# Hybrid layer: causal and memory attention, gMLP, output projection, layer norm

A Trainium2 kernel in Tile, and a series of changes to it. Each change is traced through the code, then its result is given.

The kernel streams weight pieces by DMA in the order of `STREAM`, splits each into a high and a low F32R part, and multiplies them on the tensor engine against split activations, accumulating in PSUM; the first K block of the first piece is multiplied unsplit, as F32. Projections feed memory attention, causal attention with rotary positions, and a gMLP branch; attention steps are queued with `after` and issued by `pump` between matmuls. The gated results land in `yX`, which the five blocks of `OUT_COLS` project back into `hX` together with the scaled residual. `finish` then normalizes each 128-row half piece by piece, the first piece on the scalar and GPSIMD engines and the others on the vector engine, and stores it. Tracked accesses to tiles give the semaphore waits between engines, and pools with a fixed number of buffers per tag give the slots.

## The inputs

The reference program's inputs, by name, type and shape:

~~~text
x: float32 [1, 256, 2048]
mem: float32 [1, 256, 2048]
positions: int32 [1, 256]
w_in: float32 [1, 2048, 6656]
w_mem_kv: float32 [1, 2048, 1024]
gmlp_ln_g: float32 [1, 512]
gmlp_ln_b: float32 [1, 512]
gmlp_w_s: float32 [1, 4, 128, 128]
gmlp_b_s: float32 [1, 4, 128]
w_out: float32 [1, 2048, 2048]
ln_g: float32 [1, 2048]
ln_b: float32 [1, 2048]
~~~

## The kernel

This version passes the check below.

~~~python
import math
from contextlib import ExitStack
import concourse.bass as bass
import concourse.tile as tile
from concourse import mybir
from concourse.masks import make_identity
from concourse._compat import with_exitstack
F32 = mybir.dt.float32
F32R = mybir.dt.float32r
I32 = mybir.dt.int32
BF16 = mybir.dt.bfloat16
AF = mybir.ActivationFunctionType
ALU = mybir.AluOpType
AX = mybir.AxisListType
P = 128
S = 256
D = 2048
KT = D // P
NT = S // P
HD = 128
NW = 512
ROPE_THETA = 10000.0
LN_EPS = 1e-5
ALPHA = 2.0 ** 0.25
SCALE = HD ** -0.5
NEG = -1e30
GELU_C = math.sqrt(2.0 / math.pi)
GELU_A = 0.044715
MAGIC = 1.5 * 2.0 ** 23
PI_F = 3.1415925
Q_MO, K_MO, V_MO, G_MO, U_GM, V_GM, G_GM, Q_ME, G_ME = 0, 8, 16, 24, 32, 36, 40, 44, 48
STREAM = [("N", "mem", 4 * P, NW)] + [("T", "mem", b) for b in range(4)]
STREAM += [("T", "in", Q_ME + b) for b in range(4)] + [("T", "in", G_ME + b) for b in range(4)]
for _g in range(2):
    STREAM.append(("N", "in", (V_MO + 4 * _g) * P, NW))
    for _h in range(4 * _g, 4 * _g + 4):
        STREAM += [("T", "in", K_MO + _h), ("T", "in", Q_MO + _h), ("T", "in", G_MO + _h)]
STREAM.append(("N", "in", V_GM * P, NW))
STREAM += [("T", "in", U_GM + b) for b in range(4)] + [("T", "in", G_GM + b) for b in range(4)]
OUT_ORDER = [0, 1, 2, 3, 4, 5, 6, 7, 12, 13, 14, 15, 8, 9, 10, 11]
OUT_COLS = [(0, 512), (512, 512), (1024, 512), (1536, 256), (1792, 256)]
STREAM += [("N", "out", c, w) for c, w in OUT_COLS]
FINISH = [(0, 512), (512, 512), (1024, 512), (1536, 256), (1792, 256)]
PIECE = 1024
LEAD = 3
N_WARM = 7
def pieces_of(item):
    width = P if item[0] == "T" else item[3]
    kts = PIECE // width
    return KT // kts, kts, width
def _two_pi_parts():
    parts, rest = [], 2.0 * math.pi
    for bits in (9, 9, 9, 9):
        ulp = 2.0 ** (math.floor(math.log2(rest)) - bits + 1)
        c = math.floor(rest / ulp) * ulp
        parts.append(c)
        rest -= c
    parts.append(rest)
    return parts
@with_exitstack
def hymba_layer(ctx: ExitStack, tc: tile.TileContext, xT, memT, x, pos, inv_freq, w, wsT, b_s,
                gln_g, gln_b, ln_g, ln_b, out):
    nc = tc.nc
    def pool(name, bufs, space=None):
        kw = {"space": space} if space is not None else {}
        return ctx.enter_context(tc.tile_pool(name=name, bufs=bufs, **kw))
    const = pool("const", 1)
    big = pool("big", 1)
    wp = pool("wp", 1)
    act = pool("act", 2)
    work = pool("work", 2)
    ps_acc = pool("ps_acc", 4, bass.MemoryType.PSUM)
    ps_side = pool("ps_side", 4, bass.MemoryType.PSUM)
    def f32(ap):
        return ap.bitcast(F32)
    def bcast(v, n):
        return bass.AP(tensor=v.tensor, offset=v.offset, ap=[[0, P], [1, n]])
    def split(hi, lo, src):
        nc.scalar.activation(hi, src, AF.Copy)
        nc.vector.tensor_tensor(out=lo, in0=src, in1=f32(hi), op=ALU.subtract)
    def mm3(o, a, b, start, stop):
        nc.tensor.matmul(o, a[0], b[0], start=start, stop=False)
        nc.tensor.matmul(o, a[0], b[1], start=False, stop=False)
        nc.tensor.matmul(o, a[1], b[0], start=False, stop=stop)
    zero = const.tile([P, NW], BF16, name="zero")
    nc.vector.memset(zero, 0.0)
    idle = ps_side.tile([P, NW], F32, tag="side", name="idle")
    for _ in range(N_WARM):
        nc.tensor.matmul(idle, zero[:, :P], zero, start=True, stop=True)
    pieces = []
    for i, item in enumerate(STREAM):
        n, kts, width = pieces_of(item)
        for j in range(n):
            pieces.append((i, j, kts, width))
    first_piece = {}
    for n, (i, j, _, _) in enumerate(pieces):
        if j == 0:
            first_piece[i] = n
    ready, first = {}, {}
    def load_piece(n):
        if n >= len(pieces) or n in ready:
            return
        i, j, kts, width = pieces[n]
        raw = wp.tile([P, kts, width], F32, tag="wraw", name="wraw", bufs=6)
        hi = wp.tile([P, kts, width], F32R, tag="whi", name="whi", bufs=LEAD + 1)
        lo = wp.tile([P, kts, width], F32R, tag="wlo", name="wlo", bufs=LEAD + 1)
        src = w[n].rearrange("p (k n) -> p k n", k=kts)
        if n == 0:
            a = wp.tile([P, S], F32, tag="araw", name="araw0", bufs=3)
            nc.sync.dma_start(a, memT[:, 0, :])
            for c in range(0, width, S):
                nc.sync.dma_start(raw[:, 0, c:c + S], src[:, 0, c:c + S])
            first.update(a=a, w=raw[:, 0, :])
            load_act(memT, memX, 1, 1)
            nc.sync.dma_start(raw[:, 1, :], src[:, 1, :])
            split(hi[:, 1, :], lo[:, 1, :], raw[:, 1, :])
        else:
            nc.sync.dma_start(raw, src)
            split(hi, lo, raw)
        if n == 1:
            split(memX[:, 0, 0, :], memX[:, 0, 1, :], first["a"])
        if 0 < n < first_piece[1]:
            load_act(memT, memX, kts * n, kts)
        ready[n] = (hi, lo)
    memX = big.tile([P, KT, 2, S], F32R, tag="mem", name="memX")
    xX = big.tile([P, KT, 2, S], F32R, tag="x", name="xX")
    def load_act(src, dst, k0, n):
        raw = wp.tile([P, 2, S], F32, tag="araw", name="araw", bufs=3)
        nc.sync.dma_start(raw[:, :n, :], src[:, k0:k0 + n, :])
        split(dst[:, k0:k0 + n, 0, :], dst[:, k0:k0 + n, 1, :], raw[:, :n, :])
    slots, clock = {}, [0]
    def after(n, fn):
        slots.setdefault(clock[0] + n, []).append(fn)
    def pump():
        for fn in slots.pop(clock[0], []):
            fn()
        clock[0] += 1
    item = [0]
    def next_pieces(hook=None):
        i = item[0]
        item[0] += 1
        n, kts, width = pieces_of(STREAM[i])
        for j in range(n):
            for m in range(LEAD + 1):
                load_piece(first_piece[i] + j + m)
            if hook is not None:
                hook(j)
            yield j, kts, ready.pop(first_piece[i] + j)
    def proj_t(X, hook=None):
        assert STREAM[item[0]][0] == "T"
        acc = ps_acc.tile([P, 2, S], F32, tag="acc", name="acc")
        flat = acc.rearrange("p a s -> p (a s)")
        for j, kts, (hi, lo) in next_pieces(hook):
            for m in range(kts):
                k = j * kts + m
                nc.tensor.matmul(flat, hi[:, m, :], X[:, k].rearrange("p a s -> p (a s)"), start=k == 0, stop=False)
                nc.tensor.matmul(acc[:, 0, :], lo[:, m, :], X[:, k, 0, :], start=False, stop=k == KT - 1)
                if m % 4 == 3:
                    pump()
        part = work.tile([P, S], F32, tag="part", name="part")
        nc.scalar.activation(part, acc[:, 1, :], AF.Copy)
        r = work.tile([P, S], F32, tag="projT", name="projT")
        nc.vector.tensor_tensor(out=r, in0=acc[:, 0, :], in1=part, op=ALU.add)
        return r
    def proj_n(X, order=range(KT), hook=None, apart=False):
        assert STREAM[item[0]][0] == "N"
        width = STREAM[item[0]][3]
        acc = [ps_acc.tile([P, width], F32, tag="acc", name="acc") for _ in range(NT)]
        def tile_of(t, j, kts, hi, lo):
            for m in range(kts):
                k = order[j * kts + m]
                tk = slice(t * P, (t + 1) * P)
                mm3(acc[t], (X[:, k, 0, tk], X[:, k, 1, tk]), (hi[:, m, :], lo[:, m, :]),
                    j + m == 0, j * kts + m == KT - 1)
        held = []
        for j, kts, (hi, lo) in next_pieces(hook):
            held.append((j, kts, hi, lo))
            if apart:
                tile_of(0, j, kts, hi, lo)
                continue
            for m in range(kts):
                k = order[j * kts + m]
                if X is memX and k == 0:
                    for c in range(0, width, S):
                        for t in range(NT):
                            nc.tensor.matmul(acc[t][:, c:c + S], first["a"][:, t * P:(t + 1) * P],
                                             first["w"][:, c:c + S], start=c == 0, stop=False)
                    continue
                for t in range(NT):
                    tk = slice(t * P, (t + 1) * P)
                    mm3(acc[t], (X[:, k, 0, tk], X[:, k, 1, tk]), (hi[:, m, :], lo[:, m, :]),
                        j + m == 0, j * kts + m == KT - 1)
                pump()
        if apart:
            yield acc[0]
            for h in held:
                tile_of(1, *h)
            yield acc[1]
        else:
            yield from acc
    ident = const.tile([P, P], F32, name="ident")
    make_identity(nc, ident)
    causal = const.tile([P, 3, P], F32, name="causal")
    nc.gpsimd.memset(causal, 0.0)
    for b in (0, 2):
        nc.gpsimd.affine_select(out=causal[:, b, :], in_=causal[:, b, :], compare_op=ALU.is_ge, fill=NEG / SCALE,
                                base=0, pattern=[[-1, P]], channel_multiplier=1)
    cosT = const.tile([P, S], F32, name="cosT")
    sinT = const.tile([P, S], F32, name="sinT")
    def rotary():
        posi = work.tile([P, S], I32, tag="y", name="posi")
        nc.sync.dma_start(posi, bcast(pos, S))
        invf = const.tile([P, 1], F32, name="invf")
        nc.sync.dma_start(invf, inv_freq)
        a = work.tile([P, S], F32, tag="ropes", name="ang")
        m = work.tile([P, S], F32, tag="part", name="angm")
        n = work.tile([P, S], F32, tag="part", name="angn")
        r = work.tile([P, S], F32, tag="projT", name="angr")
        c = _two_pi_parts()
        big_c = [v * 2.0 ** 14 for v in c]
        def less(dst, src, mult, const_):
            nc.vector.scalar_tensor_tensor(out=dst, in0=mult, scalar=-const_, in1=src, op0=ALU.mult, op1=ALU.add)
        def near(dst, src, per):
            nc.vector.tensor_scalar(out=dst, in0=src, scalar1=1.0 / per, scalar2=MAGIC, op0=ALU.mult, op1=ALU.add)
            nc.vector.tensor_scalar(out=dst, in0=dst, scalar1=-MAGIC, scalar2=None, op0=ALU.add)
        nc.vector.tensor_copy(a, posi)
        nc.vector.tensor_scalar(out=a, in0=a, scalar1=invf, scalar2=None, op0=ALU.mult)
        near(m, a, 2.0 * math.pi * 2.0 ** 14)
        less(a, a, m, big_c[0])
        less(a, a, m, big_c[1])
        less(r, a, m, big_c[2])
        near(n, r, 2.0 * math.pi)
        less(a, a, n, c[0])
        less(a, a, m, big_c[2])
        less(a, a, n, c[1])
        less(a, a, m, big_c[3])
        less(a, a, n, c[2])
        less(a, a, m, big_c[4])
        less(a, a, n, c[3])
        less(a, a, n, c[4])
        nc.vector.tensor_scalar(out=a, in0=a, scalar1=PI_F, scalar2=-PI_F, op0=ALU.min, op1=ALU.max)
        nc.scalar.activation(sinT, a, AF.Sin)
        nc.scalar.activation(r, a, AF.Sin, scale=0.5)
        nc.vector.tensor_tensor(out=r, in0=r, in1=r, op=ALU.mult)
        nc.vector.tensor_scalar(out=cosT, in0=r, scalar1=-2.0, scalar2=1.0, op0=ALU.mult, op1=ALU.add)
        nc.vector.tensor_scalar(out=sinT[P // 2:], in0=sinT[P // 2:], scalar1=-1.0, scalar2=None, op0=ALU.mult)
    def split_pair(src, tag, hi=0):
        t = act.tile([P, 2, S], F32R, tag=tag, name=tag, bufs=4)
        split(t[:, hi, :], t[:, 1 - hi, :], src)
        return t
    def rope(q):
        half = P // 2
        sw = work.tile([P, S], F32, tag="ropes", name="ropes")
        nc.vector.tensor_tensor(out=sw[:half], in0=q[half:], in1=sinT[half:], op=ALU.mult)
        nc.vector.tensor_tensor(out=sw[half:], in0=q[:half], in1=sinT[:half], op=ALU.mult)
        nc.vector.tensor_tensor(out=q, in0=q, in1=cosT, op=ALU.mult)
        nc.vector.tensor_tensor(out=q, in0=q, in1=sw, op=ALU.add)
        return q
    def silu2(g, tag, bufs=2):
        th = work.tile([P, S], F32, tag="ropes", name="th")
        nc.scalar.activation(th, g, AF.Tanh, scale=0.5)
        o = act.tile([P, S], F32, tag=tag, name=tag, bufs=bufs)
        nc.vector.scalar_tensor_tensor(out=o, in0=th, scalar=1.0, in1=g, op0=ALU.add, op1=ALU.mult)
        return o
    def gelu2(g, width, out_):
        sq = work.tile([P, width], F32, tag="gl", name="gl")
        nc.scalar.activation(sq, g, AF.Square)
        nc.vector.tensor_scalar(out=sq, in0=sq, scalar1=GELU_A, scalar2=1.0, op0=ALU.mult, op1=ALU.add)
        nc.vector.tensor_tensor(out=sq, in0=sq, in1=g, op=ALU.mult)
        nc.scalar.activation(sq, sq, AF.Tanh, scale=GELU_C)
        nc.vector.scalar_tensor_tensor(out=out_, in0=sq, scalar=1.0, in1=g, op0=ALU.add, op1=ALU.mult)
        return out_
    def rsqrt(dst, var, eps):
        e = work.tile([P, 2], F32, tag="rsq", name="rsq")
        nc.vector.memset(e[:, 1:2], -0.5)
        nc.vector.tensor_scalar(out=e[:, 0:1], in0=var, scalar1=eps, scalar2=None, op0=ALU.add)
        nc.gpsimd.tensor_tensor(out=dst, in0=e[:, 0:1], in1=e[:, 1:2], op=ALU.pow)
    def values(acc, tag):
        r = []
        for t in range(NT):
            v = act.tile([P, 2, NW], F32R, tag=tag, name=tag, bufs=2)
            split(v[:, 0, :], v[:, 1, :], acc[t])
            r.append(v)
        return r
    def attention(q, k, v, h, gate, et, is_causal):
        wide = [P, 2 * P] if is_causal else [2 * P, 2 * P]
        at = [0, wide[0]]
        total = sum(wide)
        hd = slice(h * P, (h + 1) * P)
        st = {}
        def scores():
            sc = ps_side.tile([P, 2 * S], F32, tag="side", name="sc")
            kl, kh = k[:, 0, :], k[:, 1, :]
            for t in range(NT):
                qh, ql = (q[:, i, t * P:(t + 1) * P] for i in range(2))
                if is_causal and t == 0:
                    nc.tensor.matmul(sc[:, :S].rearrange("p (a b) -> p a b", a=2), qh, k[:, :, :P], start=True, stop=False)
                    nc.tensor.matmul(sc[:, P:S], ql, kh[:, :P], start=False, stop=True)
                else:
                    mm3(sc[:, t * S:(t + 1) * S], (qh, ql), (kh, kl), True, True)
            if is_causal:
                src = work.tile([P, total], F32, tag="gl", name="ms")
                nc.vector.tensor_tensor(out=src, in0=sc[:, P:], in1=causal.rearrange("p a b -> p (a b)"), op=ALU.add)
                nc.vector.tensor_tensor(out=src[:, :P], in0=sc[:, :P], in1=src[:, :P], op=ALU.add)
            else:
                src = sc
            stat = work.tile([P, 3, NT], F32, tag="stat", name="stat")
            p = work.tile([P, total // P, P], F32, tag="p", name="p")
            pf = p.rearrange("p a b -> p (a b)")
            for t in range(NT):
                nc.vector.reduce_max(stat[:, 0, t:t + 1], src[:, at[t]:at[t] + wide[t]], axis=AX.X)
            nc.vector.tensor_scalar(out=stat[:, 0, :], in0=stat[:, 0, :], scalar1=-SCALE, scalar2=None, op0=ALU.mult)
            for t in range(NT):
                ts_ = slice(at[t], at[t] + wide[t])
                nc.scalar.activation(pf[:, ts_], src[:, ts_], AF.Exp, bias=stat[:, 0, t:t + 1], scale=SCALE,
                                     accum_out=stat[:, 1, t:t + 1])
            nc.vector.reciprocal(stat[:, 2, :], stat[:, 1, :])
            for t in range(NT):
                ts_ = slice(at[t], at[t] + wide[t])
                nc.vector.tensor_scalar(out=pf[:, ts_], in0=pf[:, ts_], scalar1=stat[:, 2, t:t + 1], scalar2=0.5,
                                        op0=ALU.mult, op1=ALU.mult)
            st["p"] = p
        def turn():
            tp = ps_side.tile([P, total // P, P], F32, tag="side", name="ptp")
            blocks = [(0, 0), (1, 0), (1, 1)] if is_causal else [(0, 0), (1, 0), (0, 1), (1, 1)]
            for n, (t, b) in enumerate(blocks):
                nc.tensor.transpose(tp[:, n, :], st["p"][:, at[t] // P + b, :], ident)
            pT = work.tile([P, 2, 2 * S], F32R, tag="pT", name="pT")
            split(pT[:, 0, :total], pT[:, 1, :total], tp.rearrange("p a b -> p (a b)"))
            st["pT"] = pT
        def weigh():
            pv = ps_side.tile([P, 2 * S], F32, tag="side", name="pv")
            pT = st["pT"]
            y = work.tile([P, S], F32, tag="y", name="y")
            vh, vl = ([v[b][:, i, hd] for b in range(NT)] for i in range(2))
            if is_causal:
                last = slice(S, S + P)
                mm3(pv[:, :S], (vh[0], vl[0]), (pT[:, 0, :S], pT[:, 1, :S]), True, True)
                nc.tensor.matmul(pv[:, S:].rearrange("p (a b) -> p a b", a=2), vh[1], pT[:, :, last], start=True, stop=False)
                nc.tensor.matmul(pv[:, S:S + P], vl[1], pT[:, 0, last], start=False, stop=True)
                part = work.tile([P, P], F32, tag="part", name="pvp")
                nc.vector.reduce_sum(part, pv[:, P:].rearrange("p (a b) -> p b a", a=3), axis=AX.X)
                nc.vector.tensor_tensor(out=y[:, :P], in0=pv[:, :P], in1=gate[h][:, :P], op=ALU.mult)
                nc.vector.tensor_tensor(out=y[:, P:], in0=part, in1=gate[h][:, P:], op=ALU.mult)
            else:
                for b in range(NT):
                    src = slice(b * S, (b + 1) * S)
                    mm3(pv[:, :S], (vh[b], vl[b]), (pT[:, 0, src], pT[:, 1, src]), b == 0, b == NT - 1)
                nc.vector.tensor_tensor(out=y, in0=pv[:, :S], in1=gate[h], op=ALU.mult)
            split(yX[0][:, et, 0, :], yX[0][:, et, 1, :], y)
        after(6, scores)
        after(11, turn)
        after(14, weigh)
    yX = [None]
    mv = values(list(proj_n(memX)), "mv")
    mk = []
    for h in range(4):
        def hook(j, h=h):
            load_act(xT, xX, 4 * h + 2 * j, 2)
            if h == 0 and j == 0:
                rotary()
        mk.append(split_pair(proj_t(memX, hook), "mk", 1))
    qme = [split_pair(proj_t(xX), "qme") for _ in range(4)]
    yX[0] = big.tile([P, KT, 2, S], F32R, tag="mem", name="yX")
    gme = {}
    for h in range(4):
        attention(qme[h], mk[h], mv, h, gme, 12 + h, False)
        gme[h] = silu2(proj_t(xX), "gme", 4)
    late = {}
    def load_late():
        ws = act.tile([P, 4, P], F32, tag="vg", name="ws")
        nc.sync.dma_start(ws, wsT)
        for g in range(4):
            nc.gpsimd.affine_select(out=ws[:, g, :], in_=ws[:, g, :], compare_op=ALU.is_ge, fill=0.0,
                                    base=0, pattern=[[1, P]], channel_multiplier=-1)
        wsx = act.tile([P, 2, 4, P], F32R, tag="wsx", name="wsx", bufs=1)
        split(wsx[:, 0], wsx[:, 1], ws)
        bs = act.tile([P, 4, P], F32, tag="bs", name="bs", bufs=1)
        nc.sync.dma_start(bs, bass.AP(tensor=b_s.tensor, offset=b_s.offset, ap=[[0, P], [P, 4], [1, P]]))
        gg = act.tile([P, NW], F32, tag="gg", name="gg", bufs=1)
        nc.sync.dma_start(gg, bcast(gln_g, NW))
        gb = act.tile([P, NW], F32, tag="gb", name="gb", bufs=1)
        nc.sync.dma_start(gb, bcast(gln_b, NW))
        late.update(ws=wsx, bs=bs, gg=gg, gb=gb)
    for grp in range(2):
        v = values(list(proj_n(xX)), "v")
        for h in range(4):
            k = split_pair(rope(proj_t(xX)), "mk", 1)
            q = split_pair(rope(proj_t(xX)), "qme")
            gate = {}
            attention(q, k, v, h, gate, 4 * grp + h, True)
            gate[h] = silu2(proj_t(xX), "gmo")
        if grp == 0:
            load_late()
    vl = []
    for acc in proj_n(xX):
        g = gelu2(acc, NW, act.tile([P, NW], F32, tag="vg", name="vg", bufs=2))
        st = work.tile([P, 6], F32, tag="bn", name="bn")
        nc.vector.bn_stats(st, g)
        mvr = work.tile([P, 2], F32, tag="mvr", name="mvr")
        nc.vector.bn_aggr(mvr, st)
        rs = work.tile([P, 1], F32, tag="rs", name="rs")
        rsqrt(rs, mvr[:, 1:2], 4.0 * LN_EPS)
        nc.vector.scalar_tensor_tensor(out=g, in0=g, scalar=mvr[:, 0:1], in1=late["gg"], op0=ALU.subtract, op1=ALU.mult)
        nc.vector.scalar_tensor_tensor(out=g, in0=g, scalar=rs, in1=late["gb"], op0=ALU.mult, op1=ALU.add)
        vx = act.tile([P, 2, NW], F32R, tag="mv", name="vx")
        split(vx[:, 0, :], vx[:, 1, :], g)
        vl.append(vx)
    um = {}
    def mix(g):
        gs = slice(g * P, (g + 1) * P)
        pm = ps_side.tile([P, NT, 2, P], F32, tag="side", name="pm")
        w2 = late["ws"][:, :, g, :]
        for t in range(NT):
            nc.tensor.matmul(pm[:, t], vl[t][:, 0, gs], w2, start=True, stop=False)
            nc.tensor.matmul(pm[:, t, 0, :], vl[t][:, 1, gs], w2[:, 0, :], start=False, stop=True)
        o = um[g].rearrange("p (t n) -> p t n", t=NT)
        mixed = work.tile([P, NT, P], F32, tag="gl", name="mixed")
        nc.vector.tensor_tensor(out=mixed, in0=pm[:, :, 0, :], in1=late["bs"][:, g:g + 1, :].to_broadcast([P, NT, P]),
                                op=ALU.add)
        nc.vector.tensor_tensor(out=mixed, in0=pm[:, :, 1, :], in1=mixed, op=ALU.add)
        nc.vector.tensor_tensor(out=o, in0=o, in1=mixed, op=ALU.mult)
    for g in range(4):
        um[g] = gelu2(proj_t(xX), S, act.tile([P, S], F32, tag="gme", name="um", bufs=4))
        after(8 + g, lambda g=g: mix(g))
    for g in range(4):
        gate = silu2(proj_t(xX), "gmo")
        y = work.tile([P, S], F32, tag="y", name="ygm")
        nc.vector.scalar_tensor_tensor(out=y, in0=um[g], scalar=0.25, in1=gate, op0=ALU.mult, op1=ALU.mult)
        split(yX[0][:, 8 + g, 0, :], yX[0][:, 8 + g, 1, :], y)
    xs, lg, lb = {}, {}, {}
    def load_x(n):
        c, wd = OUT_COLS[n]
        for t in range(NT):
            xs[t, n] = act.tile([P, wd], F32, tag="v", name="xs", bufs=2)
            nc.sync.dma_start(xs[t, n], x[t, :, c:c + wd])
    def load_ln():
        for n in range(4):
            for lst, src, tag in ((lg, ln_g, "mk"), (lb, ln_b, "qme")):
                lst[n] = act.tile([P, NW], F32, tag=tag, name="lnp", bufs=4)
                nc.sync.dma_start(lst[n], bcast(src[n * NW:(n + 1) * NW], NW))
    hX = big.tile([P, NT, D], F32, tag="x", name="hX")
    bn = [act.tile([P, len(OUT_COLS), 6], F32, tag=f"obn{t}", name=f"obn{t}", bufs=1) for t in range(NT)]
    def finish(t):
        mvr = work.tile([P, 2], F32, tag="mvr", name="omv")
        nc.vector.bn_aggr(mvr, bn[t].rearrange("p a b -> p (a b)"))
        rs = work.tile([P, 1], F32, tag="rs", name="ors")
        rsqrt(rs, mvr[:, 1:2], LN_EPS)
        nm = work.tile([P, 1], F32, tag="nm", name="nm")
        neg = work.tile([P, 1], F32, tag="neg", name="neg")
        nc.vector.tensor_scalar(out=neg, in0=mvr[:, 0:1], scalar1=-1.0, scalar2=None, op0=ALU.mult)
        nc.gpsimd.tensor_tensor(out=nm, in0=neg, in1=rs, op=ALU.mult)
        for c, wd in FINISH:
            cs, ls = slice(c, c + wd), slice(c % NW, c % NW + wd)
            o, g, b = hX[:, t, cs], lg[c // NW][:, ls], lb[c // NW][:, ls]
            if c == 0:
                nc.scalar.activation(o, o, AF.Identity, scale=rs, bias=nm)
                nc.gpsimd.tensor_tensor(out=o, in0=o, in1=g, op=ALU.mult)
                nc.gpsimd.tensor_tensor(out=o, in0=o, in1=b, op=ALU.add)
            else:
                nc.vector.scalar_tensor_tensor(out=o, in0=o, scalar=mvr[:, 0:1], in1=g, op0=ALU.subtract, op1=ALU.mult)
                nc.vector.scalar_tensor_tensor(out=o, in0=o, scalar=rs, in1=b, op0=ALU.mult, op1=ALU.add)
            if c:
                nc.sync.dma_start(out[t, :, cs], o)
        cs = slice(0, FINISH[0][1])
        nc.scalar.dma_start(out[t, :, cs], hX[:, t, cs])
    for n, (c, wd) in enumerate(OUT_COLS):
        last = n == len(OUT_COLS) - 1
        def hook(j, n=n):
            if j == 0:
                load_x(n)
                if n == 1:
                    load_ln()
        for t, acc in enumerate(proj_n(yX[0], OUT_ORDER, hook, apart=last)):
            cs = slice(c, c + wd)
            nc.vector.scalar_tensor_tensor(out=hX[:, t, cs], in0=xs[t, n], scalar=ALPHA, in1=acc,
                                           op0=ALU.mult, op1=ALU.add)
            nc.vector.bn_stats(bn[t][:, n, :], hX[:, t, cs])
            if last:
                finish(t)
def kernel(x, mem, positions, w_in, w_mem_kv, gmlp_ln_g, gmlp_ln_b, gmlp_w_s, gmlp_b_s, w_out, ln_g, ln_b):
    import numpy as np
    import concourse.bacc as bacc
    from concourse.bass_utils import run_bass_kernel_spmd
    def stationary(a):
        return a[0].T.reshape(KT, P, S).transpose(1, 0, 2)
    mats = {"mem": w_mem_kv[0], "in": w_in[0], "out": w_out[0][np.concatenate([np.arange(P) + P * e for e in OUT_ORDER])]}
    stream = []
    for item in STREAM:
        n, kts, width = pieces_of(item)
        c = item[2] * P if item[0] == "T" else item[2]
        stream.append(mats[item[1]][:, c:c + width].reshape(n, kts, P, width).transpose(0, 2, 1, 3).reshape(n, P, PIECE))
    inv_freq = (ROPE_THETA ** (-np.arange(64, dtype=np.float64) / 64)).astype(np.float32)
    ins = {
        "xT": stationary(x),
        "memT": stationary(mem),
        "xrow": x[0].reshape(NT, P, D),
        "pos": positions[0],
        "inv_freq": np.concatenate([inv_freq, inv_freq])[:, None],
        "weights": np.concatenate(stream),
        "wsT": gmlp_w_s[0].transpose(2, 0, 1),
        "b_s": gmlp_b_s[0],
        "gln_g": gmlp_ln_g[0],
        "gln_b": gmlp_ln_b[0],
        "ln_gv": ln_g[0],
        "ln_bv": ln_b[0],
    }
    nc = bacc.Bacc("TRN2", target_bir_lowering=False, num_devices=1)
    arrays, args = {}, []
    for name, a in ins.items():
        a = np.ascontiguousarray(a)
        arrays[name] = a
        args.append(nc.dram_tensor(name, a.shape, mybir.dt.from_np(a.dtype), kind="ExternalInput").ap())
    o = nc.dram_tensor("out", (NT, P, D), F32, kind="ExternalOutput").ap()
    with tile.TileContext(nc) as tc:
        hymba_layer(tc, *args, o)
    r = run_bass_kernel_spmd(nc, [arrays], core_ids=[0])
    return r.results[0]["out"].reshape(1, S, D)
~~~

## The check

Each version is built for the chip and then run in the instruction-level simulator with its race detector on. The run must end, and the outputs must be finite and agree with the reference within bounds. A version can fail by a data race (a PSUM bank conflict among them), a semaphore race, a deadlock, NaN or inf, wrong values, a read of memory that it has not written, or a refusal by the build. The simulator fills memory that was never written with NaN and refuses most reads of bytes that still belong to an earlier tile. Tile gives a tile its slot at its first write; tiles of one tag take their slots in the order in which the code first writes them, while other ready work may be reordered; a deadlock over slots is found when the kernel is built.

## Change 1, to the kernel above

~~~diff
--- before.py
+++ after.py
@@ -40,7 +40,7 @@
 OUT_ORDER = [0, 1, 2, 3, 4, 5, 6, 7, 12, 13, 14, 15, 8, 9, 10, 11]
 OUT_COLS = [(0, 512), (512, 512), (1024, 512), (1536, 256), (1792, 256)]
 STREAM += [("N", "out", c, w) for c, w in OUT_COLS]
-FINISH = [(0, 512), (512, 512), (1024, 512), (1536, 256), (1792, 256)]
+FINISH = [(0, 448), (448, 64), (512, 512), (1024, 512), (1536, 384), (1920, 128)]
 PIECE = 1024
 LEAD = 3
 N_WARM = 7
~~~

The FINISH list now cuts the final normalization into six column pieces, dividing the first 512 columns at 448 and the last 512 at 1920. Two things are to be checked: whether each piece lies inside a single NW-wide tile of `lg` and `lb`, and whether the `nc.scalar.dma_start` of `FINISH[0][1]` columns and the `nc.sync.dma_start` calls together store every column of `out` once.

In `finish` a piece takes `lg[c // NW][:, ls]` and `lb[c // NW][:, ls]`, where `ls` runs from `c % NW` to `c % NW + wd` and `NW` is 512. The six pieces select tile 0 at 0–448, tile 0 at 448–512, tile 1 at 0–512, tile 2 at 0–512, tile 3 at 0–384 and, for `c` = 1920, tile 3 at 384–512. No end passes 512, so each piece reads one gain tile and one bias tile, at the columns that belong to `cs`.

The piece with `c == 0` skips `if c:`. After the loop `cs = slice(0, FINISH[0][1])` is columns 0–448, and `nc.scalar.dma_start` stores exactly those. The other five pieces go through `nc.sync.dma_start`: 64 + 512 + 512 + 384 + 128 = 1600 columns, starting at 448.

Each piece begins where the one in front of it ends, and 448 + 1600 = 2048 = `D`. Every column of `out` is therefore stored once for each `t`.

Verdict: it passes the check.

Result: the version passed the check.

## Change 2, on top of change 1

~~~diff
--- before.py
+++ after.py
@@ -40,7 +40,7 @@
 OUT_ORDER = [0, 1, 2, 3, 4, 5, 6, 7, 12, 13, 14, 15, 8, 9, 10, 11]
 OUT_COLS = [(0, 512), (512, 512), (1024, 512), (1536, 256), (1792, 256)]
 STREAM += [("N", "out", c, w) for c, w in OUT_COLS]
-FINISH = [(0, 448), (448, 64), (512, 512), (1024, 512), (1536, 384), (1920, 128)]
+FINISH = [(0, 512), (512, 512), (1024, 256), (1280, 256), (1536, 256), (1792, 256)]
 PIECE = 1024
 LEAD = 3
 N_WARM = 7
~~~

The FINISH list now has a first piece of 512 columns, a second of 512, and four of 256 covering the upper half. Two things are to be checked: whether the slice `ls` at 1280 and at 1792 picks the gain and bias columns matching `cs`, and whether the six pieces cover all D columns of `hX` with neither gap nor overlap.

`NW` is 512, and `ls` is `slice(c % NW, c % NW + wd)`. For `c` = 1280, `c // NW` is 2 and `c % NW` is 256, so the piece reads columns 256–512 of `lg[2]` and `lb[2]`. `load_ln` filled tile 2 from `src[n * NW:(n + 1) * NW]`, that is from vector elements 1024–1535, so these columns hold elements 1280–1535, the range of `cs`. For `c` = 1792 the tile is 3 and the columns are again 256–512, holding elements 1792–2047. Gain and bias match `cs` in both.

The pieces start at 0, 512, 1024, 1280, 1536 and 1792 with widths 512, 512, 256, 256, 256 and 256. Each start equals the preceding start plus width, and the last ends at 2048 = `D`, so there is no gap and no column is normalized twice.

The first piece is stored by `nc.scalar.dma_start` over `FINISH[0][1]` = 512 columns; the other five, 1536 columns, pass `if c:` and are stored by `nc.sync.dma_start`. Together they fill `out`.

Verdict: it passes the check.

Result: the version passed the check.

## Change 3, on top of change 2

~~~diff
--- before.py
+++ after.py
@@ -40,7 +40,7 @@
 OUT_ORDER = [0, 1, 2, 3, 4, 5, 6, 7, 12, 13, 14, 15, 8, 9, 10, 11]
 OUT_COLS = [(0, 512), (512, 512), (1024, 512), (1536, 256), (1792, 256)]
 STREAM += [("N", "out", c, w) for c, w in OUT_COLS]
-FINISH = [(0, 512), (512, 512), (1024, 256), (1280, 256), (1536, 256), (1792, 256)]
+FINISH = [(0, 384), (384, 128), (512, 512), (1024, 512), (1536, 256), (1792, 256)]
 PIECE = 1024
 LEAD = 3
 N_WARM = 7
~~~

The FINISH list now divides the first 512 columns at 384 and takes the other 1536 columns in pieces of 512, 512, 256 and 256. Two things are to be checked: whether columns 384 to 511, now on the `nc.vector` path, get the same normalization and a store of their own, and whether the `nc.scalar.dma_start` of `FINISH[0][1]` columns covers exactly the piece at `c == 0`.

Columns 384 to 511 form the piece `(384, 128)`. Since `c` is not 0 it takes the two `nc.vector.scalar_tensor_tensor` lines: first (o − `mvr[:, 0:1]`) · g, then that times `rs` plus b. The piece at 0 computes o · `rs` + `nm` with `nm` = −mean · `rs`, then multiplies by g and adds b. Both equal (o − mean) · rs · g + b. Here `c // NW` is 0 and `ls` is 384–512, which stays in `lg[0]` and `lb[0]`. `if c:` is true, so `nc.sync.dma_start` stores the 128 columns. They get the same normalization and their own store.

The piece at `c == 0` covers columns 0–384 and is not stored in the loop. The closing `cs = slice(0, FINISH[0][1])` is also 0–384, so `nc.scalar.dma_start` sends exactly the piece that the `nc.gpsimd` add completed.

The widths 384 + 128 + 512 + 512 + 256 + 256 sum to 2048, with each start at the preceding end, so each column of `out` is stored once.

Verdict: it passes the check.

Result: the version passed the check.

## Change 4, on top of change 1

~~~diff
--- before.py
+++ after.py
@@ -460,10 +460,7 @@
             else:
                 nc.vector.scalar_tensor_tensor(out=o, in0=o, scalar=mvr[:, 0:1], in1=g, op0=ALU.subtract, op1=ALU.mult)
                 nc.vector.scalar_tensor_tensor(out=o, in0=o, scalar=rs, in1=b, op0=ALU.mult, op1=ALU.add)
-            if c:
-                nc.sync.dma_start(out[t, :, cs], o)
-        cs = slice(0, FINISH[0][1])
-        nc.scalar.dma_start(out[t, :, cs], hX[:, t, cs])
+            nc.sync.dma_start(out[t, :, cs], o)
     for n, (c, wd) in enumerate(OUT_COLS):
         last = n == len(OUT_COLS) - 1
         def hook(j, n=n):
~~~

The separate `nc.scalar.dma_start` after the loop in `finish` is removed, and every piece, the first included, is stored by `nc.sync.dma_start` inside the loop. Two things are to be checked: whether the store of the first piece is ordered after the `nc.gpsimd` add that completes it in `hX`, and whether the in-loop stores write every column of `out` once.

For `c == 0` the view `o` is `hX[:, t, 0:448]`. The `nc.scalar.activation` writes it, the first `nc.gpsimd.tensor_tensor` multiplies by g in place, the second adds b in place, and only then does the code reach `nc.sync.dma_start(out[t, :, cs], o)`, which reads the same columns. That read after a write of a tracked tile gives the sync queue a wait on the semaphore of the add. The Trainium skill, page "GPSIMD Engine Reference", states that such an instruction completes only when all eight cores' writes have drained into SBUF. The store therefore sends finished values.

Later stores may sit behind that wait on the sync queue, but the chain that ends in the add needs only `hX`, `rs`, `nm`, `lg[0]` and `lb[0]`; none of these comes from a store to `out`, so no circle arises.

The loop runs over six pieces, now each stored once: 448 + 64 + 512 + 512 + 384 + 128 = 2048, adjoining end to start. The removed line was the only other store, so `out` is covered once.

Verdict: it passes the check.

Result: the version passed the check.

## Change 5, to the kernel above

~~~diff
--- before.py
+++ after.py
@@ -40,7 +40,7 @@
 OUT_ORDER = [0, 1, 2, 3, 4, 5, 6, 7, 12, 13, 14, 15, 8, 9, 10, 11]
 OUT_COLS = [(0, 512), (512, 512), (1024, 512), (1536, 256), (1792, 256)]
 STREAM += [("N", "out", c, w) for c, w in OUT_COLS]
-FINISH = [(0, 512), (512, 512), (1024, 512), (1536, 256), (1792, 256)]
+FINISH = [(0, 512), (512, 512), (1024, 512), (1536, 384), (1920, 128)]
 PIECE = 1024
 LEAD = 3
 N_WARM = 7
~~~

The last two FINISH pieces move their boundary from column 1792 to column 1920, so they no longer match the last two entries of OUT_COLS. Two things are to be checked: whether the piece at 1536 reads `hX[:, t]` only after both projection blocks it spans are written, and whether `ls` for both pieces stays inside `lg[3]` and `lb[3]`.

The piece `(1536, 384)` reads columns 1536–1919 of `hX[:, t]`. Block 3 of `OUT_COLS` writes 1536–1791 and block 4 writes 1792–2047, both by `nc.vector.scalar_tensor_tensor`. `finish(t)` is called only under `if last:`, at `n` = 4, after block 4's write for that `t`; block 3 was written one pass earlier.

Position on the vector queue alone would not suffice: the Trainium skill, page "VectorE: DVE Perf Modes", says a read straight after a same-engine write can be stale without a semaphore. Here the accesses to `hX` are tracked, so both writes are waited for. Besides, `nc.vector.bn_aggr` reads all five rows of `bn[t]`, each made by a `bn_stats` that has read its block, and the piece needs the resulting `mvr`. Both blocks are complete.

For `c` = 1536, `c % NW` is 0 and `ls` is 0–384; for 1920 it is 384 and `ls` is 384–512. Both have `c // NW` = 3, so they divide the 512 columns of `lg[3]` and `lb[3]` exactly, ending at 2048.

Verdict: it passes the check.

Result: the version passed the check.

## Change 6, on top of change 1

~~~diff
--- before.py
+++ after.py
@@ -446,11 +446,9 @@
         nc.vector.bn_aggr(mvr, bn[t].rearrange("p a b -> p (a b)"))
         rs = work.tile([P, 1], F32, tag="rs", name="ors")
         rsqrt(rs, mvr[:, 1:2], LN_EPS)
-        nm = work.tile([P, 1], F32, tag="nm", name="nm")
-        neg = work.tile([P, 1], F32, tag="neg", name="neg")
-        nc.vector.tensor_scalar(out=neg, in0=mvr[:, 0:1], scalar1=-1.0, scalar2=None, op0=ALU.mult)
-        nc.gpsimd.tensor_tensor(out=nm, in0=neg, in1=rs, op=ALU.mult)
-        for c, wd in FINISH:
+        nm = work.tile([P, 1], F32, tag="rs", name="nm")
+        nc.vector.scalar_tensor_tensor(out=nm, in0=mvr[:, 0:1], scalar=-1.0, in1=rs, op0=ALU.mult, op1=ALU.mult)
+        for c, wd in [(0, 512), (512, 512), (1024, 512), (1536, 256), (1792, 256)]:
             cs, ls = slice(c, c + wd), slice(c % NW, c % NW + wd)
             o, g, b = hX[:, t, cs], lg[c // NW][:, ls], lb[c // NW][:, ls]
             if c == 0:
~~~

In `finish`, one `nc.vector` instruction now computes `nm` into a tile of tag `rs`, replacing `neg` and the `nc.gpsimd` multiply, and the loop takes a literal piece list instead of FINISH. Two things are to be checked: whether `rs` and `nm` keep separate slots while both are read, and whether the closing store's `FINISH[0][1]` columns match the piece normalized at `c == 0`.

`work = pool("work", 2)` gives the tag `rs` two slots. In `finish(0)` the tile `rs` is first written by the `nc.gpsimd` power in `rsqrt`, then `nm` by the new `nc.vector.scalar_tensor_tensor`, which reads `rs`; they hold one slot each. In `finish(1)` the next `rs` waits for the readers of the tile whose slot it takes: for the first `rs` these are the `nm` instruction, the `nc.scalar.activation` and four vector pieces, for the first `nm` the activation alone, all in `finish(0)`. Its `nm` waits in the same way for the readers of the other tile. Both tiles stay separate, and `nm` is −mean · `rs`, as the bias requires.

The literal list begins with `(0, 512)`, so columns 0–511 are normalized at `c == 0`, and `if c:` skips their store. The literal's other four pieces store columns 512–2047. The closing `cs = slice(0, FINISH[0][1])` still uses `FINISH`, whose first entry is `(0, 448)`, so `nc.scalar.dma_start` sends columns 0–447.

Columns 448–511 of `out` have no store: 64 columns in each of the 256 rows. They are finished in `hX` but never leave it, and the output there keeps the NaN fill.

Verdict: it produces NaN or inf.

Result: the version produced NaN or inf.

~~~text
output 0 (1, 256, 2048): relative error nan (under 2e-2 is asked for); farthest at (0, 0, 448): nan for -5.619324684143066; 16384 of 524288 elements are not finite
~~~
